# A change to a kernel

A Trainium2 kernel in raw Bass. Each change is traced through the code before it is run; then its result is given, and at the end why.

## The inputs

From the reference program:

~~~python
D_MODEL = 1024
BATCH = 1
SEQ = 256
DEPTH = 2
MIX_WIDTH = D_MODEL
N_MIXERS = 4
GROUP_WIDTH = MIX_WIDTH // N_MIXERS
N_GROUP_HEADS = 4
HEAD_DIM = GROUP_WIDTH // N_GROUP_HEADS
SHORT_CONV_WIDTH = 3
CHUNK = 128
IDX_HEADS = 4
IDX_DIM = 64
TOPK_MAX = 256
CONF_CONV_WIDTH = 31
Q_BLOCK = 128
ROPE_THETA = 10000.0
FFN_HIDDEN = -(-8 * D_MODEL // (3 * 256)) * 256
NORM_EPS = 1e-6
LN_EPS = 1e-5
NEG = -1e30
SPLIT_SIZES = (GROUP_WIDTH, GROUP_WIDTH, GROUP_WIDTH,
               GROUP_WIDTH, GROUP_WIDTH,
               GROUP_WIDTH, GROUP_WIDTH, GROUP_WIDTH,
               IDX_HEADS * IDX_DIM, IDX_DIM, IDX_HEADS,
               GROUP_WIDTH, GROUP_WIDTH)
IN_COLS = sum(SPLIT_SIZES)
DEPTH_2 = 1
GRID_W = 64
CTX_LEN = 256
D_MIX = D_MODEL
D_MLSTM = D_MIX // 2
MLSTM_HEADS = 4
MLSTM_DH = D_MLSTM // MLSTM_HEADS
QKV_BLOCK = 4
N_QKV_BLOCKS = D_MLSTM // QKV_BLOCK
CONV_K = 3
D_FOURIER = D_MIX - D_MLSTM
FOURIER_GROUPS = 4
D_IN_PROJ = 2 * D_MLSTM + D_FOURIER
def setup_inputs(seed=0):
    out = dict(first_inputs(seed))
    for name, value in second_inputs(seed + 1).items():
        if name != "x":
            out[name + "_2"] = value
    return out
def setup_inputs(seed=0):
    import zlib
    import numpy as np
    out = dict(_drawn_inputs(seed))
    spreads = {}
    factors = {'gmlp_ln_b': 3.81,
     'b_conf': 3.083,
     'g_post_ffn_2': 4.79,
     'mlstm_norm_w_2': 2.848,
     'b_router_group_2': 2.685,
     'b_router_expert_2': 5.661}
    for name, (base, spread) in spreads.items():
        noise = np.random.default_rng([zlib.crc32(name.encode()), seed]).standard_normal(out[name].shape)
        drawn = base * np.exp(spread * noise) if base else spread * noise
        out[name] = jnp.asarray(drawn.astype(out[name].dtype))
    for name, factor in factors.items():
        out[name] = (out[name] * factor).astype(out[name].dtype)
    return out
~~~

## The kernel

This version passes the check below. Parts that the changes do not touch are left out, as marked.

~~~python
from collections import deque
from contextlib import ExitStack
import numpy as np
import concourse.bass as bass
from concourse import mybir
F32, F32R, I32 = mybir.dt.float32, mybir.dt.float32r, mybir.dt.int32
ALU = mybir.AluOpType
ACT = mybir.ActivationFunctionType
AX = mybir.AxisListType
P = 128
T = 256
NT = T // P
D = 1024
KD = D // P
DEPTH = 2
G = 256
H = 4
HD = G // H
TOPK = 64
SHORT, LONG = 3, 31
FFN = 2816
FB = 256
NFB = FFN // FB
NEG = -1e30
TAKEN = -3e38
EPS, LN_EPS = 1e-6, 1e-5
CTX = 256
S2 = CTX + T
MW = 512
MH = 4
DH = MW // MH
NMOD = 6
ADA_BLOCKS, ADA_STEPS = 8, 64
NE, EPG, NG = 16, 4, 4
DE = 512
CAP = 64
FIXED = 4
SORTED = NE - FIXED
OVER = 8
NCHUNK = NE + OVER
PASSES = [(0, 1), (2, 3), (6, 7), (4,), tuple(range(12, NE)), (5,), (8, 9), (10, 11)] + [(c, c + 1) for c in range(NE, NCHUNK, 2)]
NPASS = len(PASSES)
MAIN = NPASS - OVER // 2
RING = 7
PICKS = TURNS = 4
PAIRS = 2 * T
WC = 8
HALVES = [(p, kind, h, e) for p in range(NPASS) for kind in range(3) for h in range(2) for e in range(len(PASSES[p]))]
EXTRA = 2
PLACES = EXTRA + 2 * RING
# ... lines 51 to 57 stand in the diff
    lent = iter(range(PLACES, PLACES + len(LENT)))
    late = iter(range(PLACES + len(LENT), PLACES + len(LENT) + len(LATE)))
    free = deque()
    for q in range(len(HALVES)):
        if q in LENT:
            home[q] = next(lent)
        elif q in LATE:
            home[q] = next(late)
        elif q < PLACES + len(LENT):
            home[q] = next(kept)
        else:
            before[q] = free.popleft()
            home[q] = home[before[q]]
        if q not in LENT:
            free.append(q)
        loads[q] = loads[before[q]] + 1 if q in before else 1
    return home, before, loads
HOME, BEFORE, LOADS = homes()
T_OFF, T_OVER = NE + OVER - FIXED, 2 * (NE + OVER - FIXED)
GRID_W, POS_BASE, ROPE_THETA = 64, 10000.0, 10000.0
C_GMIX, C_GFFN, C_SHORT = 0, KD, 2 * KD
C_LONG = C_SHORT + 2 * SHORT
C_BCONF = C_LONG + 2 * LONG
C_LNG, C_LNB, C_BS = C_BCONF + 2, C_BCONF + 4, C_BCONF + 6
N_PRM = C_BS + H
C2_PREMIX, C2_PREFFN, C2_CONV = 0, KD, 2 * KD
C2_CONVB = C2_CONV + 3 * MH
C2_NORM, C2_SKIP, C2_C = C2_CONVB + MH, C2_CONVB + 2 * MH, C2_CONVB + 3 * MH
C2_IG, C2_FG = C2_C + 2 * KD, C2_C + 2 * KD + 1
N_PRM2 = C2_FG + 1
ROWS = 32 + MH
K_ID, K_COS, K_SIN = 0, P, P + 2 * HD
K_CC = K_SIN + 2 * HD
K_SC = K_CC + P
K_DFT = K_SC + P
K_RANK = K_DFT + NT * 2 * T
FREQ = T // 2 + 1
K_SLOT = K_RANK + NE
K_BEFORE = K_SLOT + P
K_ONES = K_BEFORE + P
N_CONST = K_ONES + P
IN_COLS = {"vqi": 512, "kwi": 68, "dadg": 512, "qk": 512, "guv": 512, "abac": 512, "ah": 256}
IN_AT = dict(zip(IN_COLS, np.cumsum([0] + [KD * w for w in IN_COLS.values()])[:-1].tolist()))
BLOCK = 3 * KD * FB
GU = 2 * KD * FB
SUBS, SUB = 6, BLOCK // 6
TAPS_FIRST = 18
IN_SUBS = 20
DADG, VQI, QK, OUT0, OUT1 = 0, 4, 8, 12, 16
DVE_STEPS, POOL_STEPS = 129, 8
N_SCRATCH = 13440
class Banks:
    def __init__(self):
        self.count, self.at = [0] * 8, {}
    def add(self, bank, *names, times=1):
        for name in names:
            self.at[name] = (bank, self.count[bank])
            self.count[bank] += times
GATHERED = {1: range(0, KD)}
def next_choices(p):
    return (0, 1) if p == 0 else (p + 1,) if p + 1 not in (MAIN, NPASS) else ()
def layer_banks():
    b = Banks()
    for bank, name in [
        (0, "tx1_00"), (1, "tx1_01"), (2, "tx1_10"), (3, "tx1_11"), (4, "vqi0"), (5, "vqi1"), (6, "kwi0"),
        (7, "kwi1"), (0, "da"), (1, "dg"), (2, "riT0"), (3, "riT1"), (4, "qk0"), (5, "qk1"), (2, "sc0a"),
        (0, "sc0b"), (3, "sc1a"), (6, "sc1b"), (7, "guv0"), (6, "guv1"), (1, "ab"), (4, "ac"), (5, "ah"),
# ... lines 125 to 137 left out
def second_banks():
# ... lines 139 to 152 left out
    for n, name in enumerate(("q0", "q1", "q2", "q3", "k0", "k1", "k2", "k3")):
# ... lines 154 to 187 left out
    for p in range(NPASS):
        b.add(4, f"eG{p}")
        b.add(5, f"eU{p}")
        if p == MAIN:
# ... lines 192 to 228 left out
        self.eng, self.sem, self.base, self.n = eng, sem, base, 0
# ... lines 230 to 237 left out
def build(nc, a, out):
    ctx = ExitStack()
    with ctx:
# ... lines 241 to 244 left out
        def rounded_place(name, of, at, *shape):
            return nc.alloc_sbuf_tensor_at(name, [P, *shape], F32R, offset=placed[of] + 4 * at)
        def sem(name):
            return ctx.enter_context(nc.semaphore(name))
# ... lines 249 to 261 left out
        for n, name in enumerate(("hT", "hC", "yT")):
            placed[name] = placed["acts"] + 4 * n * KD * T
        rstd = sb("rstd", [P, 8])
        half = sb("half", [P, 8])
# ... lines 266 to 314 left out
        nmx, nms, rsum, rinv = (lay.take(NT, H) for _ in range(4))
# ... lines 316 to 358 left out
        logit, diff, above = (again.take(NT, NG + 1, EPG) for _ in range(3))
# ... lines 360 to 371 left out
        which = Region(kwi_w[:, :, :].rearrange("p k n -> p (k n)"), 544).take(NE + OVER - FIXED, NE)
# ... lines 373 to 399 left out
        hc = extra[:, 1, :].rearrange("p (k t) -> p k t", k=KD)
        hl_l = rounded_place("hl_l", "hT", 0, KD, T)
        xm_h, z_h, u_h = rest_flat[:, 8192:12288], rest_flat[:, 4096:8192], w_l[:, 0, :]
        xT = Region(scratch, N_SCRATCH, xn2_at).take(KD, T)
        squared = Region(scratch, N_SCRATCH, cb_at).take(NT, D)
        after_out = Region(scratch, N_SCRATCH, ft_at)
        w_all, partial = after_out.take(KD, 32), after_out.take(NT, P)
        fP = Region(scratch, N_SCRATCH, xn2_at).take(4, T)
        w_m = Region(scratch, N_SCRATCH, 2 * BLOCK).take(2, 4, P)
        w_f = Region(kwi_w[:, :, :].rearrange("p k n -> p (k n)"), 544).take(4, P)
        early = Region(scratch, BLOCK, cb_at)
        pos, gfin = early.take(NT, D), early.take(D)
        acc = [m[:, 1, :], m[:, 2, :]]
        szT = hC[:, 0:4, :]
        u_rows = hC[:, 4:8, :].rearrange("p k t -> p (k t)").rearrange("p (t c) -> p t c", t=NT)
        w3 = Region(m[:, 3, :], 4096)
        bd = w3.take(3, MH, P)
        w_if, w_sum = w3.take(3 * MH, 32), w3.take(P)
        E = [Region(m[:, s, :], 4096, 2048 * n).take(2, 4, T) for s in (2, 3) for n in range(2)]
        flat = blocks_w[:, :, :].rearrange("p s n -> p (s n)")
        ring = [flat[:, s * 4096:(s + 1) * 4096] for s in range(3)] + [m[:, s, :] for s in (2, 3, 1, 0)]
        ring_half = [r[:, h * 2048:(h + 1) * 2048] for r in ring for h in range(2)]
        ring_half[-2:-2] = [extra[:, n, :] for n in range(EXTRA)]
        ring_half.append(yT[:, :, :].rearrange("p k t -> p (k t)"))
        ring_half += [Region(scratch, N_SCRATCH, 4096 + 2048 * n).take(2048) for n in range(2)]
        ring_half += [rows[:, :, :].rearrange("p k t -> p (k t)") for rows in (hC, hT)]
        ahead_of_z, behind_xm, behind_z = Region(flat, 4096), Region(flat, 2 * BLOCK, 8192), Region(flat, 8192, 4096)
        qT, kT, vT = ahead_of_z.take(MH, S2), ahead_of_z.take(MH, S2), behind_xm.take(MH, S2)
        cum, rmax, gi, rr = (behind_xm.take(S2) for _ in range(4))
        vtok = behind_z.take(4, MH, DH + 1)
        gf, gx = (behind_z.take(S2) for _ in range(2))
        filled = [sem(f"filled{n}") for n in range(8)]
        drained = [sem(f"drained{n}") for n in range(8)]
        dve_step, pool_step, passed = sem("dve_step"), sem("pool_step"), sem("passed")
        ident_in, tables_in, prm2_in = sem("ident_in"), sem("tables_in"), sem("prm2_in")
        x_in, warm_ready = [sem(f"x{t}_in") for t in range(NT)], sem("warm_ready")
        prm_in, rows_ws_in, kwi_in, ab_in = sem("prm_in"), sem("rows_ws_in"), sem("kwi_in"), sem("ab_in")
        ah_in = sem("ah_in")
        m_in = [sem(f"m{n}_in") for n in range(4)]
        acc_in, ada_in, ada_step = sem("acc_in"), [sem(f"ada{n}_in") for n in range(2)], sem("ada_step")
        gu_in, down_in = ([sem(f"{w}{n}_in") for n in range(2)] for w in ("gu", "down"))
        in_hi, in_lo, h1_rounded, h1_ready = sem("in_hi"), sem("in_lo"), sem("h1_rounded"), sem("h1_ready")
        mix_rounded, mix_ready = sem("mix_rounded"), sem("mix_ready")
        ffn_hi, ffn_lo, h_rounded, h_ready = sem("ffn_hi"), sem("ffn_lo"), sem("h_rounded"), sem("h_ready")
        block_used = [sem(f"block{n}_used") for n in range(2)]
        half_ready = sem("half_ready")
        ss_ready, rstd_ready, xn_ready = sem("ss_ready"), sem("rstd_ready"), sem("xn_ready")
        ri_ready, rq_ready, ws_ready = sem("ri_ready"), sem("rq_ready"), sem("ws_ready")
        score_ready, score_masked = sem("score_ready"), sem("score_masked")
        sel_ready, sel_masked = sem("sel_ready"), sem("sel_masked")
        conv_ready, var_ready, norm_rstd = sem("conv_ready"), sem("var_ready"), sem("norm_rstd")
        v_norm, v_ready = sem("v_norm"), sem("v_ready")
        yb_ready, lg_ready, exp_ready, silu_ready = sem("yb_ready"), sem("lg_ready"), sem("exp_ready"), sem("silu_ready")
        gains_in = sem("gains_in")
        w2_hi, w2_lo, w2_first, h2_rounded, h2_ready = (sem("w2_hi"), sem("w2_lo"), sem("w2_first"), sem("h2_rounded"),
                                                        sem("h2_ready"))
        pos_in, ctx_in, heads_in, router_in = sem("pos_in"), sem("ctx_in"), sem("heads_in"), sem("router_in")
        wf_in = sem("wf_in")
        a_step, silu_c = sem("a_step"), sem("silu_c")
        xn_half, half_squares = sem("xn_half"), sem("half_squares")
        x_ready, zeros_ready, pre_ready, act_ready = sem("x_ready"), sem("zeros_ready"), sem("pre_ready"), sem("act_ready")
        e_made = sem("e_made")
        f_abs, f_log, scan_ready, e_masked, s_ready = (sem("f_abs"), sem("f_log"), sem("scan_ready"), sem("e_masked"),
                                                       sem("s_ready"))
        fy_summed, fy_hi, rc_ready, shift_ready = sem("fy_summed"), sem("fy_hi"), sem("rc_ready"), sem("shift_ready")
        h_var, h_rstd, hn_ready, y_ready = sem("h_var"), sem("h_rstd"), sem("hn_ready"), sem("y_ready")
        wo_hi, wo_first, wo_lo, y_hi, y_lo = sem("wo_hi"), sem("wo_first"), sem("wo_lo"), sem("y_hi"), sem("y_lo")
        e_diff, e_exp, first_weights = sem("e_diff"), sem("e_exp"), sem("first_weights")
        out_half, xh_ready = sem("out_half"), sem("xh_ready")
        tail_in = sem("tail_in")
        half_in = [sem(f"half{n}_in") for n in range(PLACES + len(LENT) + len(LATE))]
        first_half = [sem(f"{w}_half_used") for w in ("gate", "up", "down")]
        chosen_ready, choice_ready, table_ready = sem("chosen_ready"), sem("choice_ready"), sem("table_ready")
        slot_ready, y_rounded = sem("slot_ready"), sem("y_rounded")
        sorted_ready, pad_ready, xg_ready = sem("sorted_ready"), sem("pad_ready"), sem("xg_ready")
        out_ready, out_stored = sem("out_ready"), sem("out_stored")
        block = ctx.enter_context(nc.Block())
        def layer_results(l):
            return Results(filled, drained, LAY, [l * n for n in LAY.count])
        M01, M23 = 32 * DEPTH, 16 * DEPTH
        sec = Results(filled, drained, SEC, [DEPTH * n for n in LAY.count])
        B1, B0 = NFB // 2, (NFB + 1) // 2
        def exponentials(eng, h):
            if h % 2 == 0:
                eng.wait_ge(e_made, h // 2 + 1)
            else:
                sec.arrived(eng, f"rb{h // 2}1")
        @block.sync
        def _(sp):
            for t in range(NT):
                sp.dma_start(x[:, t, :], a["x"][t * P:(t + 1) * P, :]).then_inc(x_in[t], 16)
            sp.dma_start(const[:, 0:K_CC], a["const"][:, 0:K_CC]).then_inc(ident_in, 16)
            for l in range(DEPTH):
                res = layer_results(l)
                def w_in(name):
                    return a["w_in"][l, :, IN_AT[name]:IN_AT[name] + KD * IN_COLS[name]]
                def ffn_part(b, lo, hi):
                    return a["ffn"][l, b, :, lo:hi]
                def ada_part(b):
                    if b >= 2:
                        sp.wait_ge(ada_step, ADA_STEPS * l + 8 * (b - 1))
                    half = slice(2048 * (b % 2), 2048 * (b % 2 + 1))
                    if l == 0:
                        sp.dma_start(m[:, 0, half], a["w_ada"][b // 2, :, half]).then_inc(ada_in[b % 2], 16)
                    else:
                        for j in range(2):
                            sp.dma_start(m[:, b % 2, 2048 * j:2048 * (j + 1)],
                                         a["w_ada"][4 + b // 2 * 2 + j, :, half]).then_inc(ada_in[b % 2], 16)
                sp.dma_start(prm[:, :], a["prm"][l]).then_inc(prm_in, 16)
                sp.dma_start(kwi_w[:, :, :].rearrange("p k n -> p (k n)"), w_in("kwi")).then_inc(kwi_in, 16)
                if l == 0:
                    sp.dma_start(m[:, 2, :], w_in("dadg")).then_inc(m_in[2], 16)
                if l:
                    sp.wait_ge(ada_step, ADA_STEPS * l)
                sp.dma_start(m[:, 0, :], w_in("vqi")).then_inc(m_in[0], 16)
                if l == 0:
                    sp.dma_start(m[:, 1, :], w_in("qk")).then_inc(m_in[1], 16)
                    sp.dma_start(const[:, K_CC:], a["const"][:, K_CC:]).then_inc(tables_in, 16)
                sp.dma_start(lnrow.rearrange("p r n -> p (r n)"), a["gmlp_ln"][l].partition_broadcast(P)).then_inc(rows_ws_in, 16)
                sp.dma_start(wsT.rearrange("p h n -> p (h n)"), a["w_s"][l]).then_inc(rows_ws_in, 16)
                if l == 0:
                    sp.dma_start(prm2[:, :], a["prm2"]).then_inc(prm2_in, 16)
                else:
                    layer_results(l - 1).ready(sp, "y3")
                sp.dma_start(blocks_w[:, 0, 4096:6144], w_in("ah")).then_inc(ah_in, 16)
                if l:
                    layer_results(l - 1).ready(sp, "mod")
                    sp.dma_start(m[:, 1, :], w_in("qk")).then_inc(m_in[1], 16)
                sp.dma_start(blocks_w[:, 0, 0:4096], w_in("abac")).then_inc(ab_in, 16)
                res.ready(sp, "da")
                res.ready(sp, "dg")
                sp.dma_start(m[:, 3, :], w_in("guv")).then_inc(m_in[3], 16)
                for s, job in ((0, "vqi1"), (1, "qk1")):
                    src = a["w_out"][l, :, s * 4096:(s + 1) * 4096]
                    res.ready(sp, job)
                    sp.dma_start(m[:, s, :], src).then_inc(m_in[s], 16)
                if l:
                    res.ready(sp, "kwi1")
                    sp.dma_start(w_f.rearrange("p g n -> p (g n)"), a["heads_2"][:, 2048:2560]).then_inc(wf_in, 16)
                src = ffn_part(0, 0, GU)
                res.ready(sp, "ab")
                settle(sp, passed)
                sp.dma_start(blocks_w[:, 0, 0:GU], src).then_inc(gu_in[0], 16)
                sp.dma_start(blocks_w[:, 0, GU:], ffn_part(0, GU, BLOCK)).then_inc(down_in[0], 16)
                sp.dma_start(blocks_w[:, 1, 0:GU], ffn_part(1, 0, GU)).then_inc(gu_in[1], 16)
                src = ffn_part(1, GU, BLOCK)
                res.ready(sp, "av1")
                sp.dma_start(blocks_w[:, 1, GU:], src).then_inc(down_in[1], 16)
                def next_block(b, slot, used):
                    src = ffn_part(b, 0, GU)
                    res.ready(sp, "gu1", b - 2)
                    sp.dma_start(blocks_w[:, slot, 0:GU], src).then_inc(gu_in[slot], 16)
                    src = ffn_part(b, GU, BLOCK)
                    sp.wait_ge(block_used[slot], used)
                    sp.dma_start(blocks_w[:, slot, GU:], src).then_inc(down_in[slot], 16)
                res.ready(sp, "wo3")
                sp.dma_start(acc[l], a["b_ada"][l]).then_inc(acc_in, 16)
                ada_part(0)
                ada_part(1)
                if l == 0:
                    sp.dma_start(m[:, 2, :], a["w_in"][1, :, IN_AT["dadg"]:IN_AT["dadg"] + 4096]).then_inc(m_in[2], 16)
                if l == DEPTH - 1:
                    for t in range(NT):
                        sp.dma_start(ctx_x[:, t, :], a["ctx"][t * P:(t + 1) * P, :]).then_inc(ctx_in, 16)
                for b in range(2, NFB):
                    next_block(b, b % 2, B1 * l + b // 2 + b % 2)
                    if b < ADA_BLOCKS:
                        ada_part(b)
            sp.wait_ge(ada_step, ADA_STEPS * DEPTH)
            for s in range(2):
                sp.dma_start(m[:, s, :], a["w_in_2"][s]).then_inc(m_in[s], 16)
            sp.wait_ge(block_used[1], B1 * DEPTH + 1)
            sp.dma_start(gfin, a["g_final"].partition_broadcast(P)).then_inc(pos_in, 16)
            sp.dma_start(pos.rearrange("p t d -> p (t d)"), a["pos"]).then_inc(pos_in, 16)
            sp.dma_start(gb.rearrange("p q d -> p (q d)"), a["g_post"].partition_broadcast(P)).then_inc(gains_in, 16)
            sp.wait_ge(drained[3], DEPTH * LAY.count[3] + 1)
            sp.dma_start(w_rt.rearrange("p k n -> p (k n)"), a["w_router"]).then_inc(router_in, 16)
            sp.dma_start(b_rt, a["b_router"].partition_broadcast(P)).then_inc(router_in, 16)
            sec.ready(sp, "tc3")
            sp.dma_start(m[:, 3, 0:2048], a["heads_2"][:, 0:2048]).then_inc(heads_in, 16)
            sec.ready(sp, "gate3")
            sp.dma_start(m[:, 2, :], a["w_in_2"][2]).then_inc(m_in[2], 16)
            for s, job in ((1, "z1"), (0, "u1")):
                sec.ready(sp, job)
                sp.dma_start(m[:, s, :], a["w_out_2"][:, s * 4096:(s + 1) * 4096]).then_inc(m_in[s], 16)
            def half_piece(expert, kind, h):
                at = slice(kind * 4096 + h * 2048, kind * 4096 + (h + 1) * 2048)
                return a["experts"][bass.ds(expert, 1), :, at].rearrange("a p n -> p (a n)")
            def place_free(q):
                if q in BEFORE:
                    used_p, used, used_h, _ = HALVES[BEFORE[q]]
                    if used_h == 0:
                        sp.wait_ge(first_half[used], used_p + 1)
                    else:
                        sec.ready(sp, (f"eG{used_p}", f"eU{used_p}", f"eD{used_p}1")[used])
            def load_half(q, expert):
                p, kind, h, e = HALVES[q]
                src = half_piece(expert, kind, h)
                if q == LATE[0]:
                    for k in GATHERED[1][-4:]:
# ... lines 600 to 618 stand in the diff
                for q in qs:
                    p, _, _, e = HALVES[q]
                    load_half(q, PASSES[p][e])
            sec.ready(sp, f"o{MH - 1}1")
            load_first(0, 1, 2, 3, 4, 5, 6, 7, 8, 10)
            sp.wait_ge(out_half, 1)
            load_first(11, 12, 13, 14)
            sec.ready(sp, "wo3")
            load_first(*LENT_Y, 15, 16)
            sp.wait_ge(x_ready, 6)
            load_first(*LENT_A)
            for p in range(FIXED // 2):
# ... lines 631 to 640 stand in the diff
            for t in range(NT):
                for c in range(2):
                    half = slice(c * 512, (c + 1) * 512)
                    sp.wait_ge(out_ready, 2 * t + c + 1)
                    sp.dma_start(out[t * P:(t + 1) * P, half], x[:, t, half]).then_inc(out_stored, 16)
            sp.wait_ge(out_stored, 16 * 2 * NT)
        @block.tensor
        def _(pe):
            def chain(out_, pairs, first=True, last=True):
                for n, (lhsT, rhs) in enumerate(pairs):
                    ins = pe.matmul(out_, lhsT, rhs, start=first and n == 0, stop=last and n == len(pairs) - 1,
                                    skip_group_check=not (first and last))
                return ins
            def split_chain(out_, pairs, first=True, last=True):
                n = len(pairs)
                for i, ((xh, xl), (wh, wl)) in enumerate(pairs):
                    pe.matmul(out_, xh, wh, start=first and i == 0, stop=False, skip_group_check=True)
                    pe.matmul(out_, xh, wl, start=False, stop=False, skip_group_check=True)
                    ins = pe.matmul(out_, xl, wh, start=False, stop=last and i == n - 1, skip_group_check=True)
                return ins
            def unread(dst, n):
                for _ in range(n):
                    pe.matmul(dst[:, 0:2 * P], ident, const[:, K_SLOT:K_SLOT + 2 * P], start=True, stop=True)
            def modulation_sums(l, which):
                mod = layer_results(l)
                if 0 in which:
                    pe.wait_ge(ada_step, ADA_STEPS * (l + 1))
                    mod.room(pe, "mod")
                for o in which:
                    n, k, row = (o // 16, o // 2 % KD, o % 2) if l == 0 else (o // KD, o % KD, 0)
                    at = ((4 * row + 2 * n if l == 0 else 2 + 2 * n) + k // 4) * 512 + k % 4 * P
                    col = (n * KD + k) * 2 + row
                    ins = pe.matmul(bank[5][:, col:col + P], acc[l][:, at:at + P], const[:, K_ONES:K_ONES + P],
                                    start=True, stop=True)
                if len(which) and which[-1] == (31 if l == 0 else 15):
                    mod.done(ins, "mod")
            pe.wait_ge(warm_ready, 1)
            for _ in range(10):
                pe.matmul(bank[7][:, 0:T], hT[:, 0, 0:P], hT[:, 0, :], start=True, stop=True)
            pe.wait_ge(ident_in, 16)
            for l in range(DEPTH):
                res = layer_results(l)
                def to(job):
                    return bank[LAY.at[job][0]]
                def transposes(name, waits):
                    for t in range(NT):
                        if l and name == "tx1":
                            modulation_sums(l - 1, range(12 + 4 * t, 16 + 4 * t))
                        if name == "tx2":
                            res.room(pe, "tx2_11")
                            unread(bank[7], ((3, 0), (1, 0))[l][t])
                        for b in range(2):
                            waits(t, b)
                            job = f"{name}_{t}{b}"
                            res.room(pe, job)
                            for k in range(4):
                                c = (4 * b + k) * P
                                ins = pe.transpose(to(job)[:, k * P:(k + 1) * P], xn[:, t, c:c + P], ident)
                            res.done(ins, job)
                def token_job(name, w, t):
                    job, cols = f"{name}{t}", w.shape[2]
                    flat_w = w.rearrange("p k n -> p (k n)")
                    res.room(pe, job)
                    for k in range(KD):
                        n = min(P, (KD - k) * cols)
                        ins = pe.matmul(to(job)[:, 0:n], hT[:, k, t * P:(t + 1) * P], flat_w[:, k * cols:k * cols + n],
# ... lines 707 to 737 left out
                def split_by_pieces(jobs, high, low, ready):
                    wh, wl = split_view(high, low)
                    for job, _ in jobs:
# ... lines 741 to 781 left out
                for job, t, heads in (("sc0a", 0, (0, 2)), ("sc0b", 0, (1, 3)), ("sc1a", 1, (0, 2)), ("sc1b", 1, (1, 3))):
# ... lines 783 to 786 left out
                    for n, j in enumerate(heads):
# ... lines 788 to 816 left out
                for job, t, heads in (("lg0a", 0, (0, 2)), ("lg0b", 0, (1, 3)), ("lg1a", 1, (0, 2)), ("lg1b", 1, (1, 3))):
# ... lines 818 to 821 left out
                    for n, h in enumerate(heads):
# ... lines 823 to 1077 left out
            for n, (name, rows, q) in enumerate((("v", vT, 2), ("q", qT, 0), ("k", kT, 1))):
# ... lines 1079 to 1123 left out
            def head_rows(p):
                for d in range(2):
                    sec.room(pe, f"rb{p}{d}")
                for n in range(2):
                    for d in range(2):
                        r, of = 32 * d + 2 * p + n, (slice(0, 32), slice(32, ROWS))[d]
                        ins = pe.matmul(to(f"rb{p}{d}")[:, n * T:(n + 1) * T],
                                        ident[of, r:r + 1].to_broadcast([of.stop - of.start, P]),
                                        rmax[of, CTX:S2], start=True, stop=True, skip_group_check=True)
# ... lines 1133 to 1216 left out
            def partial_logits(t):
                for b in range(2):
                    sec.arrived(pe, f"t2_{t}{b}")
                sec.room(pe, f"rp{t}")
                for k in range(KD):
                    g = k % 4
                    ins = pe.matmul(to(f"rp{t}")[32 * g:32 * (g + 1), 0:P], w_all[:, k, :], xT[:, k, t * P:(t + 1) * P],
                                    start=k < 4, stop=k >= 4, skip_group_check=True)
                sec.done(ins, f"rp{t}")
            def logits(t):
                sec.arrived(pe, f"rp{t}")
                sec.room(pe, f"rt{t}")
                sec.done(pe.matmul(to(f"rt{t}")[:, 0:NG + NE], partial[:, t, :], w_sel[:, 0:NG + NE],
                                   start=True, stop=True), f"rt{t}")
            rows_of_x(0)
            sec.room(pe, "t2_10")
            unread(bank[6], 2)
            partial_logits(0)
            rows_of_x(1)
            logits(0)
            partial_logits(1)
            logits(1)
            sec.room(pe, "first0")
            unread(bank[4], 4)
            pe.wait_ge(chosen_ready, 1)
            sec.room(pe, "rank")
            before, ones = const[:, K_BEFORE:K_BEFORE + P], const[:, K_ONES:K_ONES + P]
            chain(to("rank")[:, 0:NE], [(before, chosen[:, 0, :])])
            sec.done(chain(to("rank")[:, NE:2 * NE], [(before, chosen[:, 1, :]), (ones, chosen[:, 0, :])]), "rank")
            sec.room(pe, "count")
            sec.done(chain(to("count")[:, 0:NE], [(ones, chosen[:, t, :]) for t in range(NT)]), "count")
            def gather(name, cols, w, choices):
                sec.room(pe, name)
                for n in range(512 // w):
                    k = cols * (512 // w) + n
                    pairs = [(xn_p[:, t, k * P:(k + 1) * P], choices(t)) for t in range(NT) for xn_p in (xn_h, xn_l)]
                    for i, (lhsT, rhs) in enumerate(pairs):
                        out_ = to(name)[:, n * w:(n + 1) * w]
                        if w < 512:
                            out_ = out_.rearrange("p (r q) -> p r q", r=2)
                        ins = pe.matmul(out_, lhsT, rhs, start=i == 0, stop=i == 3)
                sec.done(ins, name)
            def transposed_choice(name, p):
                sec.room(pe, name)
                for t in range(NT):
                    ins = pe.matmul(to(name)[:, t * (P + WC):(t + 1) * (P + WC)], choice[:, p % PICKS, t, :],
                                    pick_w[:, p % PICKS, WC - WC * t:P + 2 * WC - WC * t], start=True, stop=True)
                sec.done(ins, name)
            def scatter(p, results=range(4), last=False):
                for n in results:
                    t, c = n // 2, n % 2
                    if p == 0:
                        sec.room(pe, f"ye{n}")
                    for part in range(2):
                        ins = pe.matmul(bank[n][:, :], choice_t[:, p % TURNS, t * P:(t + 1) * P],
                                        y2[:, part, c * 512:(c + 1) * 512], start=p == 0 and part == 0,
                                        stop=last and part == 1, skip_group_check=True)
                    if last:
                        sec.done(ins, f"ye{n}")
            def pieces_arrived(p, kind, h):
                for e in range(len(PASSES[p])):
                    q = HALVES.index((p, kind, h, e))
                    pe.wait_ge(half_in[HOME[q]], 16 * LOADS[q])
            def weights(p, kind, h, e):
                return ring_half[HOME[HALVES.index((p, kind, h, e))]]
            def parts(p):
                w = P // len(PASSES[p])
# ... lines 1284 to 1291 stand in the diff
                            ins = pe.matmul(to(name)[rows, :], xg[:, p % 2, k, rows],
                                            weights(p, kind, h, e)[:, (k - 4 * h) * 512:(k - 4 * h + 1) * 512],
                                            start=k == 0, stop=k == KD - 1, skip_group_check=True)
                    if h == 0:
                        ins.then_inc(first_half[kind], 1)
                sec.done(ins, name)
            def expert_down(p):
                pieces_arrived(p, 2, 0)
                for c in range(2):
                    sec.room(pe, f"eD{p}{c}")
                    for j in (0, 1):
                        for e, rows in parts(p):
                            ins = pe.matmul(to(f"eD{p}{c}")[rows, :], hidden_t[:, j, rows],
                                            weights(p, 2, 0, e)[:, j * D + c * 512:j * D + (c + 1) * 512],
                                            start=j == 0, stop=False, skip_group_check=True)
                ins.then_inc(first_half[2], 1)
                def part_of_down(j, c):
                    for e, rows in parts(p):
                        ins = pe.matmul(to(f"eD{p}{c}")[rows, :], hidden_t[:, j, rows],
                                        weights(p, 2, 1, e)[:, (j - 2) * D + c * 512:(j - 2) * D + (c + 1) * 512],
# ... lines 1312 to 1318 stand in the diff
                for c in range(2):
                    if p != MAIN - 1:
                        part_of_down(2, c)
                    sec.done(part_of_down(3, c), f"eD{p}{c}")
            def gathered(p):
                ks = GATHERED.get(p, ())
                if len(ks):
                    pe.wait_ge(sorted_ready, 1)
                for k in ks:
                    gather(f"eg{k}", k, 512, lambda t: choice_all[:, t, :])
            def expert_pass(p):
                if p >= FIXED // 2:
                    pe.wait_ge(xg_ready, sum(len(q) for q in PASSES[FIXED // 2:p + 1]))
                for kind, name in enumerate((f"eG{p}", f"eU{p}")):
                    sec.room(pe, name)
                    expert_product(p, kind, name)
                gathered(p)
                if p:
                    sec.arrived(pe, f"eD{p - 1}1")
                    scatter(p - 1, (0, 1))
                sec.arrived(pe, f"eU{p}")
                sec.room(pe, f"eh{p}")
                for j in range(4):
                    ins = pe.transpose(to(f"eh{p}")[:, j * P:(j + 1) * P], hidden[:, j * P:(j + 1) * P], ident)
                sec.done(ins, f"eh{p}")
                if p:
                    scatter(p - 1, (2, 3))
                for n in next_choices(p):
                    if n < FIXED // 2:
                        pe.wait_ge(first_weights, 1)
                    else:
                        pe.wait_ge(choice_ready, n)
                    transposed_choice(f"es{n}", n)
                sec.arrived(pe, f"eh{p}")
                expert_down(p)
            unread(bank[4], 2)
            pe.wait_ge(choice_ready, 1)
            for c in range(4):
                gather(f"first{c}", c, T, lambda t: choice[:, 0:2, t, :])
            for p in range(MAIN):
                expert_pass(p)
            pe.wait_ge(table_ready, 1)
            with pe.If(pe.value_load(table_i[0:1, T_OVER:T_OVER + 1], min_val=0, max_val=OVER) > 0):
                pe.wait_ge(choice_ready, MAIN)
                transposed_choice(f"es{MAIN}", MAIN)
                for p in range(MAIN, NPASS):
                    expert_pass(p)
                sec.arrived(pe, f"eD{NPASS - 1}1")
            sec.arrived(pe, f"eD{MAIN - 1}0")
            scatter(NPASS - 1, (0,), last=True)
            sec.arrived(pe, f"eD{MAIN - 1}1")
            scatter(NPASS - 1, (1, 2, 3), last=True)
        @block.scalar
        def _(act):
            def rounded_columns(s, high, parts=range(4)):
                act.wait_ge(m_in[s], (M01, M01, M23)[s] + 16)
                if s == 0:
                    act.wait_ge(block_used[1], B1 * DEPTH + 1)
                for j in parts:
                    at = slice(j * 1024, (j + 1) * 1024)
                    act.activation(high[:, at], m[:, s, at], ACT.Copy).then_inc(w2_hi, 1)
            act.wait_ge(half_ready, 1)
            act.activation(spare[:, 4:5], half[:, 0:1], ACT.Square)
            for l in range(DEPTH):
                res = layer_results(l)
                def to(job):
                    return bank[LAY.at[job][0]]
# ... lines 1386 to 1464 left out
                act.activation(spare[:, 0:1], half[:, 0:1], ACT.Silu)
# ... lines 1466 to 1555 left out
            def modulated(name, dst, kind, row, high=None, pieces=range(4)):
# ... lines 1557 to 1559 left out
                for n in pieces:
                    sec.ready(act, f"{name}{n}")
                    for k in range(2):
                        f = 2 * n + k
                        ins = act.activation(dst[:, f, :], to(f"{name}{n}")[:, k * T:(k + 1) * T], ACT.Identity,
                                             scale=modc[:, kind + 1, f, row:row + 1], bias=modc[:, kind, f, row:row + 1])
# ... lines 1566 to 1605 left out
            act.activation(spare[:, 3:4], half[:, 0:1], ACT.Exp)
# ... lines 1607 to 1613 left out
            act.activation(spare[:, 3:4], half[:, 0:1], ACT.Exp)
# ... lines 1615 to 1627 left out
            def head_weights(h):
                for d in range(2):
                    job, of = f"rb{h // 2}{d}", h % 2 * T
                    sec.ready(act, job)
                    for c in range(4):
                        lo = P if (d, c) == (0, 3) else 0
                        hi = P if (d, c) == (1, 2) else T
                        ins = act.activation(E[h][:, d, c, lo:hi], to(job)[:, of + lo:of + hi], ACT.Exp,
# ... lines 1636 to 1715 left out
            def next_slots(p):
                w = P // len(PASSES[p])
                for e, c in enumerate(PASSES[p]):
# ... lines 1719 to 1750 left out
            for p in range(MAIN):
                expert_pass(p)
            act.wait_ge(table_ready, 1)
            with act.If(act.value_load(table_i[0:1, T_OVER:T_OVER + 1], min_val=0, max_val=OVER) > 0):
                next_slots(MAIN)
                act.wait_ge(slot_ready, MAIN + 1)
                choices(f"es{MAIN}", MAIN)
                for p in range(MAIN, NPASS):
# ... lines 1759 to 1761 left out
        def _(dve):
            dve.memset(half[:, :], -0.5).then_inc(half_ready, 1)
# ... lines 1764 to 1782 left out
            for l in range(DEPTH):
# ... lines 1784 to 1795 left out
                def gained_piece(name, gain, dst, n):
                    t, b = n // 2, n % 2
                    job = f"{name}_{t}{b}"
# ... lines 1799 to 2147 left out
            def weigh(h):
                exponentials(dve, h)
                for n, job in enumerate((f"qk{h}a", f"qk{h}b")):
                    for d in range(2):
# ... lines 2152 to 2160 left out
                        elif n == 1:
# ... lines 2162 to 2308 left out
            def slots(p, place):
                w = P // len(PASSES[p])
                for e, c in enumerate(PASSES[p]):
# ... lines 2312 to 2315 left out
            def weights(p):
                n, c = len(PASSES[p]), PASSES[p][0]
                for t in range(NT):
                    for part, src in enumerate((f32(comb_h[:, :, :]), comb_l)):
# ... lines 2320 to 2414 left out
            def picked(dst, rows, values):
                n = rows.shape[1]
                part = masked[:, 0, 0:n, :]
                S.then(dve.tensor_tensor(part, rows, values.unsqueeze(1).to_broadcast([P, n, NE]), ALU.mult))
# ... lines 2419 to 2435 left out
            def picked_both(at, rows, values):
                n = rows.shape[1]
                for t in range(NT):
                    last = S.did(dve.tensor_tensor(masked[:, t, 0:n, :], rows, values[:, t, :].unsqueeze(1).to_broadcast([P, n, NE]),
# ... lines 2440 to 2451 left out
            for p in range(1, MAIN):
                expert_pass(p)
            with dve.If(dve.value_load(table_i[0:1, T_OVER:T_OVER + 1], min_val=0, max_val=OVER) > 0):
                slot_weights(f"es{MAIN}", MAIN)
                for p in range(MAIN, NPASS):
# ... lines 2457 to 2459 left out
        def _(pool):
# ... lines 2461 to 2464 left out
            def root(S, dst, src, n, scale, eps, ready):
# ... lines 2466 to 2472 left out
                pool.tensor_tensor(rstd[:, at], v, half[:, 0:n], ALU.pow).then_inc(ready, 1)
# ... lines 2474 to 2477 left out
            for l in range(DEPTH):
# ... lines 2479 to 2506 left out
                for t in range(NT):
# ... lines 2508 to 2512 left out
                    pool.tensor_tensor(rstd[:, t:t + 1], ms[:, t:t + 1], half[:, 0:1], ALU.pow).then_inc(rstd_ready, 1)
# ... lines 2514 to 2563 left out
            def result_root(count):
                for t in range(NT):
# ... lines 2566 to 2569 left out
                    pool.tensor_tensor(rstd[:, t:t + 1], ms[:, t:t + 1], half[:, 0:1], ALU.pow).then_inc(rstd_ready, 1)
# ... lines 2571 to 2607 left out
def layouts(i):
# ... lines 2609 to 2627 left out
    for d, name in enumerate(("b_if_fwd_2", "b_if_bwd_2")):
# ... lines 2629 to 2641 left out
    for q, name in enumerate(("w_q_2", "w_k_2", "w_v_2")):
# ... lines 2643 to 2645 left out
    for d, name in enumerate(("w_if_fwd_2", "w_if_bwd_2")):
# ... lines 2647 to 2656 left out
    a["experts"] = np.concatenate([by_partition(i["w_gate_2"][0]), by_partition(i["w_up_2"][0]), by_partition(i["w_down_2"][0])], 2)
    a["const"], a["pos"] = constants()
    return {f"in_{k}": np.ascontiguousarray(v) for k, v in a.items()}
def kernel(**inputs):
# ... lines 2661 to 2664 left out
    args = {n[3:]: nc.dram_tensor(n, v.shape, F32, kind="ExternalInput").ap() for n, v in arrays.items()}
    out = nc.dram_tensor("out", (T, D), F32, kind="ExternalOutput").ap()
    build(nc, args, out)
    return run_bass_kernel_spmd(nc, [arrays], core_ids=[0]).results[0]["out"].reshape(1, T, D)
~~~

## The check

Each version is built for the chip and then run in the instruction-level simulator with its race detector on. The run must end, and the outputs must be finite and agree with the reference within bounds. A version can fail by a data race, a semaphore race, a deadlock, NaN or inf, wrong values, a read of memory that it has not written, or a refusal by the build. The simulator fills memory that was never written with NaN and refuses most reads of bytes that still belong to an earlier tile.

## Change 1, to the kernel above

~~~diff
--- before.py
+++ after.py
@@ -51,7 +51,7 @@
 LENT_Y, LENT_A = (9,), (17, 18)
 LENT = LENT_Y + LENT_A
 LATE = (36, 37)
-TAIL = tuple(q for q, (p, kind, h, _) in enumerate(HALVES) if (p, kind, h) == (MAIN - 1, 2, 1))
+TAIL = {kind: tuple(q for q, half in enumerate(HALVES) if half[:3] == (MAIN - 1, kind, 1)) for kind in (1, 2)}
 def homes():
     home, before, loads = {}, {}, {}
     kept = iter(range(PLACES))
@@ -600,19 +600,21 @@
                         sec.ready(sp, f"eg{k}")
                 place_free(q)
                 sp.dma_start(ring_half[HOME[q]], src).then_inc(half_in[HOME[q]], 16)
-            def load_pass(p, experts):
-                for q, (of, _, _, e) in enumerate(HALVES):
-                    if of == p and q > LENT[-1] and q not in TAIL:
-                        load_half(q, experts[e])
-            def load_tail(experts):
+            def load_tail(kind, experts):
                 for part in range(2):
                     cut = slice(part * D, (part + 1) * D)
-                    for q in TAIL:
-                        _, kind, h, e = HALVES[q]
+                    for q in TAIL[kind]:
+                        _, _, h, e = HALVES[q]
                         if part == 0:
                             place_free(q)
                         sp.dma_start(ring_half[HOME[q]][:, cut], half_piece(experts[e], kind, h)[:, cut])\
                             .then_inc((tail_in, half_in[HOME[q]])[part], 16)
+            def load_pass(p, experts):
+                for q, (of, _, _, e) in enumerate(HALVES):
+                    if of == p and q > LENT[-1] and not any(q in of_kind for of_kind in TAIL.values()):
+                        load_half(q, experts[e])
+                    elif of == p and q > LENT[-1] and e == 0:
+                        load_tail(HALVES[q][1], experts)
             def chosen_experts(p):
                 return [sp.value_load(table_i[0:1, c - FIXED:c - FIXED + 1], min_val=0, max_val=NE - 1) for c in PASSES[p]]
             def load_first(*qs):
@@ -631,10 +633,7 @@
                 load_pass(p, PASSES[p])
             sp.wait_ge(table_ready, 1)
             for p in range(FIXED // 2, MAIN):
-                experts = chosen_experts(p)
-                load_pass(p, experts)
-                if p == MAIN - 1:
-                    load_tail(experts)
+                load_pass(p, chosen_experts(p))
             with sp.If(sp.value_load(table_i[0:1, T_OVER:T_OVER + 1], min_val=0, max_val=OVER) > 0):
                 for p in range(MAIN, NPASS):
                     load_pass(p, chosen_experts(p))
@@ -1284,8 +1283,14 @@
                 return [(e, slice(e * w, (e + 1) * w)) for e in range(len(PASSES[p]))]
             def expert_product(p, kind, name):
                 for h in range(2):
-                    pieces_arrived(p, kind, h)
+                    quarters = (p, kind, h) == (MAIN - 1, 1, 1)
+                    if quarters:
+                        pe.wait_ge(tail_in, 16 * len(TAIL[1]))
+                    else:
+                        pieces_arrived(p, kind, h)
                     for k in range(4 * h, 4 * h + 4):
+                        if quarters and k == 6:
+                            pieces_arrived(p, kind, h)
                         if p == 0 and kind == 0 and k % 2 == 0:
                             sec.arrived(pe, f"first{k // 2}")
                         for e, rows in parts(p):
@@ -1312,7 +1317,7 @@
                                         start=False, stop=j == 3, skip_group_check=True)
                     return ins
                 if p == MAIN - 1:
-                    pe.wait_ge(tail_in, 16 * len(TAIL))
+                    pe.wait_ge(tail_in, 16 * (len(TAIL[1]) + len(TAIL[2])))
                     part_of_down(2, 0)
                     part_of_down(2, 1)
                 pieces_arrived(p, 2, 1)
~~~

### Trace

1. Hunks in order.
 - Hunk 1 turns `TAIL` from a tuple into a dict: key 1 for the up product's second half in pass `MAIN - 1`, key 2 for the down product's second half.
 - Hunk 2 gives `load_tail` a `kind` argument and calls it from inside `load_pass`. It touches `ring_half`, `tail_in` and `half_in`.
 - Hunk 3 removes the separate `load_tail(experts)` call after the last main pass.
 - Hunk 4 makes `expert_product` wait on `tail_in` before k = 4 and on `half_in` before k = 6, for (MAIN - 1, 1, 1) only.
 - Hunk 5 raises the down product's `tail_in` wait to the sum of both tails.

2. Numbers. `PASSES` has 8 fixed entries plus 4 for the overflow, so `NPASS` = 12 and `MAIN` = 8. Pass 7 is (10, 11), two experts. The passes hold 12, 12, 12, 6, 24, 6, 12, 12 halves, so pass 6 is q = 72 to 83 and pass 7 is q = 84 to 95. In pass 7 the gate is 84 to 87, up h0 is 88, 89, up h1 is 90, 91, down h0 is 92, 93 and down h1 is 94, 95. So `TAIL` = {1: (90, 91), 2: (94, 95)}. The comprehension compares `half[:3]` with a tuple, and `HALVES` holds tuples; the names are module globals. This is sound.

3. Are all of pass 7's pieces still loaded exactly once? `load_pass(7, ...)` walks q = 84 to 89 through `load_half`. At 90 the `elif` has e == 0 and calls `load_tail(1, experts)`, which loads 90 and 91; 91 has e = 1 and is skipped. Then 92, 93 load, 94 calls `load_tail(2, experts)`, and 95 is skipped. For other passes no q is in a tail, so the `elif` would need q > 18 in the right pass with the first condition false, which does not occur. Overflow passes load as earlier. Each piece is loaded once, in q order.

4. Do the quarters read match the quarters loaded? `cut` for part 0 is columns 0 to 1023 and for part 1 is 1024 to 2047. The up product at h = 1 reads `(k - 4 * h) * 512`: k = 4, 5 read columns 0 to 1023, and k = 6, 7 read 1024 to 2047. The new `if quarters and k == 6` puts `pieces_arrived` ahead of the second pair. The coverage is right, provided each wait means what it says.

5. `half_in` count. For 90 only part 1 increments `half_in[HOME[90]]`, by 16. `LOADS` counts one per load, so `16 * LOADS[q]` still matches.

6. Slots. In `homes`, q = 0 to 18 without 9, 17, 18 take the 16 kept places. Then 19 takes 0's place, and so on through 27 from 8, 28 from 10, up to 34 from 16 and 35 from 19. The `LATE` pair 36, 37 joins the free queue without taking from it, so 38 takes 20's place and afterwards `BEFORE[q]` = q - 18. So `BEFORE[90]` = 72, `BEFORE[91]` = 73, `BEFORE[92]` = 74, `BEFORE[94]` = 76, `BEFORE[95]` = 77.

7. What does the sync queue wait for between the two tails? For 90, 91: half 72 is pass 6 gate h0, so `sp.wait_ge(first_half[0], 7)`. For 92, 93: half 74 is gate h1, so `sec.ready(sp, "eG6")`. For 94, 95: half 76 is pass 6 up h0, so `sp.wait_ge(first_half[1], 7)`. All these signals come from TensorE products in pass 6, which need pass 6's pieces only. No wait concerns the completion of 90 or 91, nor TensorE's pass 7 up product.

8. Overwrite hazard: could 94 land on data still read? Its place belonged to 76, whose last reads precede the `first_half[1]` increment of pass 6. The same holds for 90 over 72 by `first_half[0]`. Those writes are guarded.

9. Now `tail_in`. Its increments, in issue order, are 90 part 0 (+16), 91 part 0 (+16), 94 part 0 (+16), 95 part 0 (+16). The first wait is `pe.wait_ge(tail_in, 16 * len(TAIL[1]))`, that is 32, meant to say that 90 and 91 part 0 have landed. Can 94's increments arrive before this wait is met by 90 and 91 alone? By step 7, after the up h0 product of pass 6 the sync queue may issue 94 and 95 at once. TensorE still has up h1, down, scatters and transposes of pass 6 and the gate of pass 7 to do before reaching the wait. All four transfers can therefore be in flight together.

10. Does the shared queue order them? The Trainium skill's page "DMA: Bandwidth & Descriptors" says a DMA's increment of 16 is made of separate engine completions, that completion is not FIFO per issuing engine, and that two DMAs in flight on one semaphore can fill each other's count. With k = 16, one engine may have posted for 90, 91 and 94 while another has posted for 90 alone; eight of each make 8 × 3 + 8 × 1 = 32. The wait of 32 passes while 91's columns 0 to 1023 are partly stale. Per-engine order does not close this, since the count sums all engines.

11. Could another wait just ahead of it on TensorE close the gap? Before it come `pieces_arrived(7, 1, 0)` on 88, 89 and the room and gate waits; none names 90 or 91. `pieces_arrived(7, 1, 1)` comes only at k = 6, after the k = 4, 5 matmuls have read the part 0 columns. Nothing closes it.

12. The later wait of 64 equals the total of all `tail_in` increments in the run, so it is sound. The former version had only the one wait at its total of 32, with two transfers. The fault arises from the new intermediate wait on a semaphore that the next tail also increments.

13. Deadlock? The wait of 32 needs 90 and 91, whose issue depends on pass 6 products only; the wait at k = 6 needs their part 1, issued directly after. The wait of 64 needs 94, 95, freed by pass 6. No cycle appears.

14. Weighing: coverage, counts, places and progress hold. The unresolved fault is the `tail_in` wait at 32, which increments from 90, 91, 94 or 95 can meet. Its consequence would be a read of unlanded weights, but the unordered increments against the wait are the first thing a detector would report. A semaphore race is forecast.

Verdict before the run: it fails with a semaphore race (chance of passing: 9 in 100).

### Result

The version failed with a semaphore race.

~~~text
SemaphoreRace: PE (I-5210) waits for semaphore $217 tail_in >= 32, which can be met by SP (I-811) (incremented it to 16), SP (I-817) (incremented it to 32) and also by SP (I-845) (incremented it to 48), SP (I-851) (incremented it to 64): on hardware the wait may pass after either.
~~~

## Trying a fix

Steps 9 and 10 found this fault: PE's wait for `tail_in` >= 32 is meant for SP's I-811 and I-817, halves 90 and 91, but I-845 and I-851, halves 94 and 95, can also meet it. The up tail needs a count apart from the down tail's.

~~~diff
--- before.py
+++ after.py
@@ -467,6 +467,6 @@
         e_diff, e_exp, first_weights = sem("e_diff"), sem("e_exp"), sem("first_weights")
         out_half, xh_ready = sem("out_half"), sem("xh_ready")
-        tail_in = sem("tail_in")
         half_in = [sem(f"half{n}_in") for n in range(PLACES + len(LENT) + len(LATE))]
+        tail_in = {1: half_in[HOME[LENT[0]]], 2: sem("tail_in")}
         first_half = [sem(f"{w}_half_used") for w in ("gate", "up", "down")]
         chosen_ready, choice_ready, table_ready = sem("chosen_ready"), sem("choice_ready"), sem("table_ready")
@@ -609,5 +609,5 @@
                             place_free(q)
                         sp.dma_start(ring_half[HOME[q]][:, cut], half_piece(experts[e], kind, h)[:, cut])\
-                            .then_inc((tail_in, half_in[HOME[q]])[part], 16)
+                            .then_inc((tail_in[kind], half_in[HOME[q]])[part], 16)
             def load_pass(p, experts):
                 for q, (of, _, _, e) in enumerate(HALVES):
@@ -1286,5 +1286,5 @@
                     quarters = (p, kind, h) == (MAIN - 1, 1, 1)
                     if quarters:
-                        pe.wait_ge(tail_in, 16 * len(TAIL[1]))
+                        pe.wait_ge(tail_in[1], 16 * (LOADS[LENT[0]] + len(TAIL[1])))
                     else:
                         pieces_arrived(p, kind, h)
@@ -1318,5 +1318,5 @@
                     return ins
                 if p == MAIN - 1:
-                    pe.wait_ge(tail_in, 16 * (len(TAIL[1]) + len(TAIL[2])))
+                    pe.wait_ge(tail_in[2], 16 * len(TAIL[2]))
                     part_of_down(2, 0)
                     part_of_down(2, 1)
~~~

The up wait becomes 48, the whole count of its semaphore: 16 from half 9, whose place is never refilled, and 32 from halves 90 and 91. PE's pass 0 wait for 16 precedes both tails through `first_half[0]`. The down wait is 32, the whole count of `tail_in[2]`. No semaphore is added, so the semaphore space stays as it was. The remaining risk is a left-out use of half 9's semaphore or a second hidden fault; both look small. Chance of passing: 90 in 100.

The patched version passed the check.

The run confirms that the message is gone and that no other failure shows; the patched version was not run on a chip. The patch cures the fault: each tail wait now equals the whole count of its semaphore, and no wait is added, so the issue order and its overlap stay. It gives up a semaphore used for half 9 alone. Holding halves 94 and 95 back until TensorE passes the up wait would also serve, at the cost of that overlap.

## Why change 1 failed

A wait tells which DMAs have landed only if every increment outside its count is ordered after the wait, or after the increments that the wait counts. Those of halves 94 and 95 were ordered after neither, which is what the run's message reports; the Trainium skill's page "DMA: Bandwidth & Descriptors" gives the reason, that DMAs in flight together can fill each other's count. On a chip the k = 4, 5 matmuls could then read stale weights. The former kernel was protected because its single wait equalled the run's total of 32.

The trace in hindsight. The forecast was right. Steps 9 to 11 decided it: 32 is an intermediate value of a semaphore with four increments, and TensorE has no earlier wait naming 90 or 91. Recounted: passes of 12, 12, 12, 6, 24, 6, 12, 12 halves make 96; pass 7 is 84 to 95; `BEFORE` is q - 18 there; step 10's 8 × 3 + 8 × 1 is 32. Step 13's absence of a cycle agrees with the pass of the patched version, which leaves the issue order alone.

To carry over. When a change adds a second batch of DMAs and an intermediate wait to a semaphore that had one wait at its total, check whether the later batch is ordered after that wait, or after the completion of the batch that the wait counts; if it is ordered after neither, the count does not tell which batch landed.
